# A change to a kernel

A Trainium2 kernel in raw Bass. Each change is traced through the code before it is run; then its result is given, and at the end why.

## The inputs

From the reference program:

~~~python
D_MODEL = 1024
BATCH = 1
SEQ = 1024
DEPTH = 1
DEC_BATCH = 8
DEC_SEQ = 4
PAST_LEN = 1024
PAGE_SIZE = 128
D_MIX = D_MODEL
MLA_HEADS = 8
QK_NOPE_DIM = 64
QK_ROPE_DIM = 32
QK_HEAD_DIM = QK_NOPE_DIM + QK_ROPE_DIM
V_HEAD_DIM = 64
Q_LORA_RANK = 256
KV_LORA_RANK = 128
MLA_WIDTH = MLA_HEADS * V_HEAD_DIM
RET_HEADS = 8
RET_DK = 64
RET_DV = 64
RET_WIDTH = RET_HEADS * RET_DV
RET_CHUNK = 128
ROPE_THETA = 10000.0
QUERY_BLOCK = 128
IN_SIZES = (Q_LORA_RANK, KV_LORA_RANK, QK_ROPE_DIM, RET_HEADS * RET_DK, RET_HEADS * RET_DK, RET_HEADS * RET_DV, RET_WIDTH)
D_IN = sum(IN_SIZES)
PEER_KEYS = 128
PEER_EXPERTS = PEER_KEYS * PEER_KEYS
PEER_HEADS = 8
PEER_QDIM = 256
PEER_TOPK = 16
PEER_BLOCK = 256
EPS = 1e-6
kernel_name = "hymba_mla_retnet_peer_step"
_drawn_inputs = setup_inputs
def setup_inputs(seed: int = 0) -> dict:
    key = jax.random.key(seed)
    ks = jax.random.split(key, 24)
    n_pages = PAST_LEN // PAGE_SIZE
    n_used = DEC_BATCH * n_pages
    n_pool = n_used + n_used // 4
    def nrm(k, shape, scale):
        return jax.random.normal(k, shape, jnp.float32) * scale
    def gain(k, shape):
        return 1.0 + 0.02 * jax.random.normal(k, shape, jnp.float32)
    page_table = jax.random.permutation(ks[0], n_pool)[:n_used].reshape(DEC_BATCH, n_pages).astype(jnp.int32)
    return {
        'x_prompt': nrm(ks[1], (BATCH, SEQ, D_MODEL), 1.0),
        'x_sample': nrm(ks[2], (DEC_BATCH, DEC_SEQ, D_MODEL), 1.0),
        'cache_kv_latent': nrm(ks[3], (DEPTH, n_pool, PAGE_SIZE, KV_LORA_RANK), 1.0),
        'cache_k_rope': nrm(ks[4], (DEPTH, n_pool, PAGE_SIZE, QK_ROPE_DIM), 1.0),
        'state_ret': nrm(ks[5], (DEPTH, DEC_BATCH, RET_HEADS, RET_DK, RET_DV), 0.5),
        'page_table': page_table,
        'attn_norm_w': gain(ks[6], (DEPTH, D_MODEL)),
        'w_in': nrm(ks[7], (DEPTH, D_MODEL, D_IN), D_MODEL ** -0.5),
        'q_a_norm_w': gain(ks[8], (DEPTH, Q_LORA_RANK)),
        'w_uq': nrm(ks[9], (DEPTH, Q_LORA_RANK, MLA_HEADS * QK_HEAD_DIM), Q_LORA_RANK ** -0.5),
        'q_norm_w': gain(ks[10], (DEPTH, QK_HEAD_DIM)),
        'kv_a_norm_w': gain(ks[11], (DEPTH, KV_LORA_RANK)),
        'w_ukv': nrm(ks[12], (DEPTH, KV_LORA_RANK, MLA_HEADS * (QK_NOPE_DIM + V_HEAD_DIM)), KV_LORA_RANK ** -0.5),
        'k_norm_w': gain(ks[13], (DEPTH, QK_HEAD_DIM)),
        'ret_norm_w': gain(ks[14], (DEPTH, RET_WIDTH)),
        'w_o': nrm(ks[15], (DEPTH, D_MIX, D_MODEL), D_MIX ** -0.5),
        'ffn_norm_w': gain(ks[16], (DEPTH, D_MODEL)),
        'w_peer_q': nrm(ks[17], (DEPTH, D_MODEL, PEER_HEADS * PEER_QDIM), D_MODEL ** -0.5),
        'peer_sub_keys1': nrm(ks[18], (DEPTH, PEER_KEYS, PEER_QDIM // 2), (PEER_QDIM // 2) ** -0.5),
        'peer_sub_keys2': nrm(ks[19], (DEPTH, PEER_KEYS, PEER_QDIM // 2), (PEER_QDIM // 2) ** -0.5),
        'peer_u': nrm(ks[20], (DEPTH, PEER_EXPERTS, D_MODEL), D_MODEL ** -0.5),
        'peer_v': nrm(ks[21], (DEPTH, PEER_EXPERTS, D_MODEL), 0.3),
    }
def setup_inputs(seed=0):
    import zlib
    import numpy as np
    out = dict(_drawn_inputs(seed))
    spreads = {}
    factors = {'q_a_norm_w': 8.0,
     'q_norm_w': 7.205,
     'k_norm_w': 8.0,
     'ret_norm_w': 3.692,
     'ffn_norm_w': 2.708}
    for name, (base, spread) in spreads.items():
        noise = np.random.default_rng([zlib.crc32(name.encode()), seed]).standard_normal(out[name].shape)
        drawn = base * np.exp(spread * noise) if base else spread * noise
        out[name] = __import__('jax').numpy.asarray(drawn.astype(out[name].dtype))
    for name, factor in factors.items():
        out[name] = (out[name] * factor).astype(out[name].dtype)
    return out
~~~

## The kernel

This version passes the check below. Parts that the changes do not touch are left out, as marked.

~~~python
from contextlib import ExitStack
import concourse.bass as bass
from concourse import mybir
ALU = mybir.AluOpType
ACT = mybir.ActivationFunctionType
F32 = mybir.dt.float32
I32 = mybir.dt.int32
U32 = mybir.dt.uint32
AX_X = mybir.AxisListType.X
P = 128
D = 1024
DC = D // P
TILES = 8
ST = 32
SEQS, STEPS = 8, 4
PAGES = 8
H = 8
NOPE, ROPE = 64, 32
QK = NOPE + ROPE
QR, KVR = 256, 128
LAT = QR + KVR + ROPE
K = 16
SLOTS = H * K
GROUPS, GS = 4, 32
U_RING, V_RING = 8, 9
PIECE = 256
N_IN, N_LAT, N_O, N_PQ = 10, 2, 4, 8
O_0 = N_IN + N_LAT
# ... lines 29 to 31 left out
B_TILES = (2, 3)
# ... lines 33 to 35 left out
SCALE = QK ** -0.5
LOWEST = -3.0e38
class Steps:
    def __init__(self, eng, sem):
        self.eng, self.sem, self.n, self.last = eng, sem, 0, None
    def done(self, instruction):
        instruction.then_inc(self.sem, 1)
        self.n += 1
        self.last = (self.sem, self.n)
    def raises(self, instruction, sem, value):
        instruction.then_inc(sem, 1)
        self.last = (sem, value)
    def wait(self, behind=0):
        if self.last is None:
            return
        sem, value = self.last
        if behind:
            assert sem is self.sem
            if value > behind:
                self.eng.wait_ge(sem, value - behind)
# ... lines 56 to 85 left out
def in_order(t):
    return S_TILE + 1 if t == TILES else t + (t > S_TILE)
# ... lines 88 to 113 left out
def wide_no(t, j):
    return WIDE_NO[t, j]
def square_no(t, j):
    return SQUARE_NO[t, j]
def over(ap, axis, shape):
    return ap.unsqueeze(axis).to_broadcast(shape)
# ... lines 120 to 126 stand in the diff
                        R_sample):
    with ExitStack() as ctx:
        mix_rows = nc.dram_tensor("mix_rows", (ST, D), F32).ap()
        pair_rows = nc.dram_tensor("pair_rows", (P, D), F32).ap()
        def sb(name, shape, dt=F32):
            return ctx.enter_context(nc.sbuf_tensor(name, shape, dt))
        def sem(name):
            return ctx.enter_context(nc.semaphore(name))
        ps = ctx.enter_context(nc.psum_tensor("ps", [P, 8, 512], F32))
        acc = ps[:, 0:2, :]
        def bank(i, n=P, w=512):
            return ps[0:n, 2 + i, 0:w]
        ident = sb("ident", [P, P])
        attn_wc = sb("attn_wc", [P, DC])
        qa_wc = sb("qa_wc", [P, 2])
        q_wb = sb("q_wb", [P, QK])
        k_wb = sb("k_wb", [P, QK])
        kva_wb = sb("kva_wb", [P, KVR])
# ... lines 145 to 158 stand in the diff
        ss = sb("ss", [P, 4])
        lat = sb("lat", [P, LAT])
        latn = sb("latn", [P, QR + KVR])
        latT = sb("latT", [P, 3, P])
        kT = sb("kT", [P, H, D])
        vN = sb("vN", [P, TILES, 512])
        qT = sb("qT", [P, H, P])
        rq = qT[:, 0:4, :].rearrange("p h q -> p (h q)")
        rk = qT[:, 4:8, :].rearrange("p h q -> p (h q)")
        rv = sb("rv", [P, 512])
        th = sb("th", [P, 512])
        R = sb("R", [P, 4, 64])
        root_x = sb("root_x", [P, 16])
        root_y = sb("root_y", [P, 16])
        root_t = sb("root_t", [P, 16])
        ms8 = sb("ms8", [P, 16])
        mx = sb("mx", [P, H])
        nb = sb("nb", [P, H])
        sums = sb("sums", [P, H])
# ... lines 178 to 185 left out
        place_p = sb("place_p", [P, P])
        place_s = sb("place_s", [ST, P])
        spread = sb("spread", [ST, P])
# ... lines 189 to 197 left out
        kd = arena[:, 3328:3840]
        sqk = xT[:, :, :].rearrange("p c q -> p (c q)")[:, 0:512]
        inT = xT
        inT_s = arena[:, 0:1024].rearrange("p (h i) -> p h i", h=H)
        osq = sqk
        oret = mix[:, 512:1024]
        rqT = mix[:, 0:512].rearrange("p (r q) -> p r q", r=4)
        rkT = mix[:, 512:1024].rearrange("p (r q) -> p r q", r=4)
        scores = arena[:, 0:2048].rearrange("p (b k) -> p b k", b=2)
# ... lines 207 to 216 left out
        codesT = sb("codesT", [P, 2, SLOTS], U32)
        coefT = sb("coefT", [P, 2, GS])
        Z = sb("Z", [P, GS * GS])
        h_cur = sb("h_cur", [P, D])
# ... lines 221 to 229 stand in the diff
                return wbuf[:, b].rearrange("p c n -> p (c n)")
            ring = (u_ring, v_ring)[(b - 2) // 4]
            at = 2 * ((b - 2) % 4)
            return ring[:, at:at + 2, :].rearrange("p a d -> p (a d)")
# ... lines 234 to 255 left out
        BATCH = 4
        spare_k = kT[:, :, 512:1024]
        spare_v = vN[:, 4:8, :].rearrange("p t c -> p (t c)")
        def of_s(t, one, other):
            return one if t == TILES else other
# ... lines 261 to 305 left out
        prob = arena[:, 1152:2180]
        pT = arena[:, 2304:3456]
# ... lines 308 to 314 stand in the diff
            return spare_k[:, 2 * (b % BATCH) + j // 4, (j % 4) * KVR:(j % 4 + 1) * KVR]
        first_in = sem("first_in")
        const_in = sem("const_in")
        const_set = sem("const_set")
        tile_in = sem("tile_in")
# ... lines 320 to 325 left out
        wide_ready = sem("wide_ready")
# ... lines 327 to 330 left out
        lat_stored = sem("lat_stored")
        latT_ps = sem("latT_ps")
        latT_ready = sem("latT_ready")
        th_ready = sem("th_ready")
        rg_ready = sem("rg_ready")
# ... lines 336 to 343 stand in the diff
        kT_ps = sem("kT_ps")
        qT_ready = sem("qT_ready")
        kT_ready = sem("kT_ready")
        rT_ps = sem("rT_ps")
# ... lines 348 to 354 stand in the diff
        scores_ps = sem("scores_ps")
        scores_ready = sem("scores_ready")
# ... lines 357 to 373 left out
        gelu_done = sem("gelu_done")
        coefT_done = sem("coefT_done")
# ... lines 376 to 430 left out
        sT_ready = sem("sT_ready")
# ... lines 432 to 436 left out
        s_pT_b = sem("s_pT_b")
        s_o_ps = sem("s_o_ps")
# ... lines 439 to 445 stand in the diff
        OUT = [4, 4, 4, 2, 2, 2]
        FRONTS = {t: PROJECT + QKV + ATTEND + OUT for t in range(TILES)}
# ... lines 448 to 455 left out
        PEER = [[2, 2], [2, 2], [2, 1], [2, 2], [2, 2], [1, 2], [2, 2], [1, 2], [2, 2]]
        TURN_OVER = 4
        def sites():
            bounds = []
            for t in range(TILES + 1):
                at = (t - 1) * SLOTS + sum(sum(two) for two in PEER[TURN_OVER:])
# ... lines 462 to 471 left out
        class Pace:
            def __init__(self, stretch):
                self.stretch, self.bounds, self.step, self.at = stretch, sites(), 0, 0
            def __call__(self):
                upto = self.bounds[self.step]
# ... lines 477 to 482 left out
        def group_no(t, g):
            return GROUPS * t + g
        block = ctx.enter_context(nc.Block())
        @block.sync
        def _(sp):
# ... lines 488 to 494 stand in the diff
                    sp.dma_start(mix[0:ST], mix_rows).then_inc(s_mix_in, 16)
# ... lines 496 to 502 stand in the diff
                    return
                loaded.add((t, w))
                b, _, held = PIECE_HOME[t, w]
                if held:
                    sp.wait_ge(piece_done, PIECE_AT[held] + 1)
                n = {N_IN: 2 * 768, N_IN + 1: 2 * 512}.get(w, DC * PIECE)
                sp.dma_start(piece_of(t, w)[:, 0:n], weights[w][:, 0:n]).then_inc(w_in_buf[b], 16)
            def store_latents(t, latent, pe, n):
# ... lines 511 to 519 stand in the diff
                    if t in HOSTS and w in (6, 8):
# ... lines 521 to 523 left out
                if t == 0:
                    for w in range(O_0, O_0 + 8):
                        load_piece(0, w)
                if t in GUESTS:
                    load_pair(t)
# ... lines 529 to 553 stand in the diff
                for w in range(O_0 + 2, PQ_0 + 2):
                    load_piece(t, w)
# ... lines 556 to 564 left out
            def load_guest(g):
                sp.wait_ge(dot_done, (g - 2) * SLOTS)
# ... lines 567 to 570 left out
            def load_pair(t):
                sp.wait_ge(piece_done, PIECE_AT[t - 1, PIECES - 1] + 1)
                sp.wait_ge(pair_out, 32 * (GUESTS.index(t) + 1))
# ... lines 574 to 614 left out
            def load_pages_tables(i):
                sp.wait_ge(scores_ready, H * B_TILES[i] + 5)
                sp.dma_start(rpages, rope_pages).then_inc(s_pages_in, 16)
                sp.wait_ge(lat_stored, 32 * (S_TILE + 2))
# ... lines 619 to 621 left out
            def store_states():
# ... lines 623 to 627 left out
                sp.dma_start(mix_rows[:, 512:1024], th[0:ST]).then_inc(s_mix_out, 16)
            load_tile(0)
            for dst, src in ((ident, eye), (attn_wc, attn_w)):
                sp.dma_start(dst[:], src).then_inc(first_in, 16)
            for w in range(2):
# ... lines 633 to 641 stand in the diff
            for w in range(O_0, PIECES):
                load_piece(TILES, w)
                if w == O_0 + 3:
                    store_y(TILES - 2)
            sp.dma_start(R_prompt.rearrange("(r h) k v -> (h k) r v", h=2), R[:]).then_inc(R_stored, 16)
# ... lines 647 to 649 left out
            sp.wait_ge(lat_stored, 32 * (TILES + 1))
# ... lines 651 to 655 left out
        def _(pool):
            pool.iota(iota16[:], [[1, K]], channel_multiplier=0, allow_small_or_imprecise_dtypes=True).then_inc(const_set, 1)
            pool.memset(Z[:], 0.0).then_inc(const_set, 1)
            def u_rows(t, k):
                i = t * SLOTS + k
                if i == 0:
                    pool.wait_ge(first_codes, 1)
                    pool.wait_ge(piece_done, PIECE_AT[0, O_0 + 3] + 1)
                elif i == K:
                    pool.wait_ge(handed, 1)
                elif k % GS == 0:
                    pool.wait_ge(handed, group_no(t, k // GS) + 1)
# ... lines 668 to 673 left out
            def v_rows(t, g, j):
                v = t * SLOTS + g * GS + j
                if v == 0:
                    pool.wait_ge(piece_done, PIECE_AT[0, O_0 + 7] + 1)
                if v >= V_RING:
                    pool.wait_ge(v_done, v - V_RING + 1)
                at = g * GS + (j if t == TILES else (j % 4) * 8 + j // 4)
# ... lines 681 to 697 left out
        def _(pe):
# ... lines 699 to 706 left out
            def v_round(t, g, r):
                if g == 0 and r == 0:
                    set_acc(t)
                if r == 0:
                    pe.wait_ge(Z_ready, group_no(t, g) + 1)
                last = r >= 14 and g == (0 if t == TILES else GROUPS - 1)
                for half in range(2):
                    for j in range(2 * r, 2 * r + 2):
                        c = j % 4
                        v = t * SLOTS + g * GS + j
                        at = (j if t == TILES else 8 * c + j // 4) * GS
# ... lines 718 to 723 left out
            def turn(t, j, src, n):
                if t == TILES and j == 1:
                    pe.wait_ge(s_mix_in, 16)
                else:
                    pe.wait_ge(wide_ready, wide_no(t, j))
# ... lines 729 to 750 left out
            def turn_guest(t):
                pe.wait_ge(g_x_ready, HOSTS.index(t) + 1)
# ... lines 753 to 755 left out
            def guest_piece(t, w):
                if w == 0:
                    pe.wait_ge(g_xT_b, HOSTS.index(t) + 1)
# ... lines 759 to 778 left out
            def project_all(t, n, slots):
# ... lines 780 to 785 left out
                for w in range(N_IN):
# ... lines 787 to 790 left out
                    if t in HOSTS and w == 0:
                        pe.wait_ge(g_xT_a, HOSTS.index(t) + 1)
# ... lines 793 to 813 left out
            def latents(t, n):
                pe.wait_ge(lat_ready, in_order(t) + 1)
# ... lines 816 to 825 left out
            def queries(t, n):
# ... lines 827 to 830 left out
                pe.wait_ge(latT_ready, in_order(t) + 1)
# ... lines 832 to 837 left out
                mm.then_inc(piece_done, 1)
# ... lines 839 to 845 stand in the diff
                for h in range(H):
# ... lines 847 to 853 stand in the diff
            def retention_inner(t, n):
                pe.wait_ge(rT_ready, in_order(t) + 1)
                rqT_, rkT_ = of_s(t, (rqT_s, rkT_s), (rqT, rkT))
                for h in range(H):
                    a = 64 * (h % 2)
                    mm = pe.matmul(ps[0:n, 2 + (0, 5)[h % 2], (h // 2) * P:(h // 2) * P + n],
                                   rkT_[a:a + 64, h // 2, 0:n], rqT_[a:a + 64, h // 2, 0:n], start=True, stop=True)
                mm.then_inc(inner_ps, 1)
# ... lines 862 to 869 stand in the diff
                weights_landed(t, N_IN + 1)
                pe.wait_ge(rotated, in_order(t) + 1)
                uk, uv = ukv_of(t)
                pe.matmul(bank(3), latT[:, 2, :], uk, start=True, stop=True)
                mm = pe.matmul(bank(4), latT[:, 2, :], uv, start=True, stop=True)
# ... lines 875 to 880 stand in the diff
                retention_inner(t, P)
# ... lines 882 to 899 stand in the diff
            def attention(t, s):
                if s < H:
                    if s == 0:
                        pe.wait_ge(o_taken, in_order(t) + 1)
                        pe.wait_ge(qT_ready, t + 1)
                        pe.wait_ge(kT_ready, t + 1)
                    else:
# ... lines 907 to 913 stand in the diff
                    if s >= 2:
# ... lines 915 to 1015 left out
            def batch_softmax(i, slots):
                pe.wait_ge(sT_ready, i + 1)
# ... lines 1018 to 1020 left out
                pe.transpose(ps[:, 5, 304:304 + STEPS], sT[0:STEPS, PAGES].rearrange("p b c -> p (b c)"),
                             ident[0:STEPS, 0:STEPS]).then_inc(s_ps, 1)
# ... lines 1023 to 1026 left out
                pe.transpose(ps[0:STEPS, 5, 0:P], prob[:, 1024:1028], ident[:]).then_inc(s_pT_ps, 1)
# ... lines 1028 to 1040 left out
                pe.transpose(ps[:, 5, 2 * P:3 * P], ol[:, :], ident[:]).then_inc(s_oT_ps, 1)
            def sample_batch(i, slots):
# ... lines 1043 to 1045 left out
                pe.wait_ge(wide_ready, wide_no(t, 1))
# ... lines 1047 to 1064 left out
            def sample_mixer(slots):
                t, n = TILES, ST
                pe.wait_ge(wide_ready, wide_no(S_TILE, 1))
# ... lines 1068 to 1072 left out
                pe.wait_ge(rg_ready, in_order(t) + 1)
# ... lines 1074 to 1078 left out
                pe.transpose(ps[0:64, 4, 0:32], kp2n[0:n, :], ident[0:n, 0:n]).then_inc(s_q_ps, 1)
# ... lines 1080 to 1104 left out
                for h in range(H):
# ... lines 1106 to 1109 left out
                    if h == 0:
                        pe.wait_ge(inner_ready, in_order(t) + 1)
# ... lines 1112 to 1115 left out
                pe.wait_ge(o_taken, in_order(t) + 1)
# ... lines 1117 to 1143 left out
        def _(act):
            own = Steps(act, act_s)
# ... lines 1146 to 1152 stand in the diff
                    act.wait_ge(Zs_set, 1)
                elif group_no(t, g) >= 1:
                    act.wait_ge(v_done, group_no(t, g) * GS)
# ... lines 1156 to 1164 left out
            def put_y(t):
                act.wait_ge(v_done, min((t + 1) * SLOTS, TILES * SLOTS + GS))
# ... lines 1167 to 1190 left out
            def square_sum(src, n, width, at, wide=junk):
                own.wait()
                out = wide if width == D else junk_lat
                return act.activation(out[0:n, 0:width], src, ACT.Square, accum_out=ss[0:n, at:at + 1])
            def norm_in(t, n):
# ... lines 1196 to 1202 stand in the diff
            def norm_guest(g):
                act.wait_ge(g_x_in, 16 * (GUESTS.index(g) + 1))
                own.wait()
                own.raises(act.activation(xT_of(g), x_g.rearrange("p (c q) -> p c q", c=DC), ACT.Square, accum_out=ss[:, 1:2]),
                           squares, square_no(g, 1))
            def guest_turned(t):
                act.wait_ge(g_turned, HOSTS.index(t) + 1)
# ... lines 1210 to 1215 left out
            def take_guest_pieces(t, i):
# ... lines 1217 to 1221 left out
                elif i < 4:
                    if i == 3:
                        act.wait_ge(pair_out, 32 * HOSTS.index(t) + 32)
# ... lines 1225 to 1228 left out
            def lat_squares(t, n):
# ... lines 1230 to 1233 left out
                if t:
                    act.wait_ge(lat_stored, 32 * in_order(t))
# ... lines 1236 to 1272 left out
            def qkv(t):
                own.done(q_squares(t, P))
                if t in B_TILES:
                    act.wait_ge(kv_ps, B_TILES.index(t) + 1)
# ... lines 1277 to 1289 left out
            def retention(t, n, banks):
                act.wait_ge(rT_ps, in_order(t) + 1)
                own.wait()
                rqT_, rkT_ = of_s(t, (rqT_s, rkT_s), (rqT, rkT))
                if t == TILES:
# ... lines 1295 to 1301 stand in the diff
                    w = (t + 1) * P
                    own.raises(act.activation(scores[:, s % 2, 0:w], scores[:, s % 2, 0:w], ACT.Exp, bias=nb[:, s:s + 1],
                                              scale=SCALE, accum_out=sums[:, s:s + 1]), prob_ready, H * t + s + 1)
# ... lines 1305 to 1437 left out
            def batch_softmax(i, slots):
# ... lines 1439 to 1447 left out
                act.wait_ge(y_stored, 16 * (B_TILES[i] - 1))
                own.raises(act.activation(pT[:, 0:512], ps[:, 6, :], ACT.Copy), s_pT_a, i + 1)
                slots()
            def sample_batch(i, slots):
                first, end = BATCH * i, BATCH * (i + 1)
                act.wait_ge(y_stored, 16 * (B_TILES[i] - 1))
                if B_TILES[i] in HOSTS:
                    act.wait_ge(pair_out, 32 * (HOSTS.index(B_TILES[i]) + 1))
# ... lines 1456 to 1501 left out
        def _(dve):
            own = Steps(dve, vec)
            def do(instruction_of, *args, behind=0, **kwargs):
                own.wait(behind)
                own.done(instruction_of(*args, **kwargs))
            def do_signal(sem_, value, instruction_of, *args, behind=0, **kwargs):
                own.wait(behind)
                own.raises(instruction_of(*args, **kwargs), sem_, value)
# ... lines 1510 to 1517 left out
            def make_coefs(t, g):
                at = slice(g * GS, (g + 1) * GS)
# ... lines 1520 to 1527 stand in the diff
                u = u_ring[:, i % U_RING, :]
                dve.tensor_tensor_reduce(u, u, xn[:, t % 2], 1.0, 0.0, ALU.mult, ALU.add,
                                         dots[:, k:k + 1]).then_inc(dot_done, 1)
# ... lines 1531 to 1537 left out
            def hand_numbers(t, g):
                if t >= 2 and g == 0:
                    dve.wait_ge(v_done, SLOTS * (t - 1))
                at = slice(g * GS, (g + 1) * GS)
                do_signal(handed, group_no(t, g) + 1, dve.transpose, codesT[:, t % 2, at], codes[:, t % 2, at])
            def hand_sample():
# ... lines 1544 to 1550 left out
                dve.wait_ge(v_done, SLOTS * (t - 1))
# ... lines 1552 to 1559 left out
            def norm_in(t, n):
                dve.wait_ge(squares, square_no(t, 1))
                at = of_s(t, 1, 0)
# ... lines 1563 to 1573 left out
            def rotate(dst, src, cos, sin, tmp, shape, signal=None):
                half = shape[-1] // 2
# ... lines 1576 to 1582 left out
            def heads(ap, d=64):
                return ap.rearrange("p (h d) -> p h d", d=d)
            def half(ap, a):
                return ap.rearrange("p (r a) d -> p a r d", a=2)[:, a]
            def rotate_retention(t, n, w, b, dst, signal=None):
                if t in GUESTS:
                    dve.wait_ge(pair_in, 16 * (GUESTS.index(t) + 1))
# ... lines 1590 to 1598 left out
            def latents(t, n):
# ... lines 1600 to 1603 left out
                if t:
                    dve.wait_ge(lat_stored, 32 * in_order(t))
# ... lines 1606 to 1608 left out
            def latents_turned(t, n):
                dve.wait_ge(latT_ps, in_order(t) + 1)
# ... lines 1611 to 1624 left out
            def rotated_key(dst, n):
                rows = rope_s if n == ST else rope_t
                do(dve.tensor_tensor, kpw[0:n], lat[0:n, QR + KVR:], k_wb[0:n, NOPE:], ALU.mult)
                rotate(dst.unsqueeze(1), kpw[0:n].unsqueeze(1), rows[0:n, 0:32].unsqueeze(1),
# ... lines 1629 to 1634 stand in the diff
                do(dve.tensor_reduce, ms8[:, 8:16], heads(sqk), AX_X, ALU.add)
                do(dve.tensor_scalar, ms8[:, 8:16], ms8[:, 8:16], ss[:, 3:4], None, ALU.add)
                do(dve.tensor_scalar, root_x[:, 0:16], ms8[:], 1.0 / QK, EPS, ALU.mult, ALU.add)
# ... lines 1638 to 1662 left out
            def group_root(o):
# ... lines 1664 to 1666 left out
                do(dve.tensor_tensor, heads(o), heads(o), over(root_y[0:n, 0:8], 2, [n, H, 64]), ALU.mult)
            def group_gate(o):
                do(dve.tensor_tensor, o, o, ret_wb[:], ALU.mult)
# ... lines 1670 to 1696 stand in the diff
                    dve.wait_ge(probT_ps, H * t + h + 1)
# ... lines 1698 to 1702 left out
                if s == H + 1:
                    dve.wait_ge(pv_ps, H * (t + 1))
                    do(dve.reciprocal, sums[:], sums[:])
                    do_signal(wide_ready, wide_no(t, 1), dve.tensor_tensor, heads(mix[:, 0:512]), heads(bank(4)),
# ... lines 1707 to 1713 stand in the diff
                dve.wait_ge(piece_done, PIECE_AT[t, O_0 + 3] + 1)
                do_signal(h_ready, t + 1, dve.tensor_tensor, resid[0:n, 512:], resid[0:n, 512:], bank(3, n), ALU.add)
            def norm_ffn(t, n):
# ... lines 1717 to 1727 stand in the diff
                    do(dve.max, values[:, 0:8], src, behind=i)
                for values, indices, src, copy in sets:
                    do(dve.max_index, indices[:, 0:8], values[:, 0:8], src, behind=b)
# ... lines 1731 to 1796 left out
            def project(t, n, slots):
                def head_before(h):
# ... lines 1799 to 1805 stand in the diff
                    dve.wait_ge(g_turned, HOSTS.index(t) + 1)
                    do_signal(g_xT_a, HOSTS.index(t) + 1, dve.tensor_tensor, xT_of(t + 1)[:, 0:4], heads(bank(2), P),
                              over(attn_wc[:, 0:4], 2, [P, 4, P]), ALU.mult)
# ... lines 1809 to 1812 left out
                if t == 0:
                    dve.wait_ge(const_in, 16 * N_CONST)
# ... lines 1815 to 1833 left out
            def gate(t, n):
                dve.wait_ge(th_ready, in_order(t) + 1)
# ... lines 1836 to 1841 left out
            def prompt_front(t, slots):
                project(t, P, slots)
                qkv(t, slots)
                slots()
# ... lines 1846 to 1852 stand in the diff
                slots()
# ... lines 1854 to 1894 left out
            def sample_retention(slots):
                t, n = TILES, ST
                dve.wait_ge(inner_ps, in_order(t) + 1)
# ... lines 1898 to 1928 left out
                dve.wait_ge(o_ps, in_order(t) + 1)
# ... lines 1930 to 1936 left out
            def pages_keys(b):
# ... lines 1938 to 1941 left out
                raw, k3, tmp = (heads(a, ROPE) for a in (raw_rows[b % BATCH], kp, kpt))
# ... lines 1943 to 1946 left out
            def key_sums(b, slots):
                c = b % BATCH
                for j in range(PAGES + 1):
# ... lines 1950 to 1954 left out
                    do_signal(kn_taken, m + 1, dve.tensor_reduce, ss_k[0:n, c, j * 8:(j + 1) * 8], heads(sqn[m % 2][0:n, :]), AX_X, ALU.add)
                pages = ss_k[:, c, 0:64].rearrange("p (j h) -> p j h", j=PAGES)
# ... lines 1957 to 1962 stand in the diff
                ry = root_s[1].rearrange("p (b c) -> p b c", b=BATCH)
# ... lines 1964 to 1969 left out
            def batch_softmax(i, slots):
# ... lines 1971 to 1979 left out
                dve.wait_ge(y_stored, 16 * (B_TILES[i] - 1))
# ... lines 1981 to 2054 left out
def shape_constants():
    import numpy as np
    f = np.float32
    def rope(pos, width):
        half = width // 2
        inv = (f(10000.0) ** (-np.arange(half, dtype=f) / f(half))).astype(f)
        ang = pos.astype(f)[:, None] * inv[None, :]
        c, s = np.cos(ang).astype(f), np.sin(ang).astype(f)
        return np.concatenate([c, c, -s, s], 1)
# ... lines 2064 to 2071 stand in the diff
        i = np.arange(c, dtype=f)
        diff = i[None, :] - i[:, None]
        return np.where(diff[None] >= 0, np.exp(lg[:, None, None] * np.maximum(diff, 0)[None]), 0).astype(f)
# ... lines 2075 to 2079 left out
    same = (seq[:, None] == np.arange(SEQS)[None, :]).astype(f)
    within = inner(STEPS)
    s_in = np.zeros((ST, H, ST), f)
    for b in range(SEQS):
# ... lines 2084 to 2091 stand in the diff
        s_same=same, eye=np.eye(P),
        place_rows=np.eye(P)[:, [32 * (i % 4) + i // 4 for i in range(P)]],
        place_new=np.array([[float(i // 32 == n % 4 and i % 32 == n // 4) for i in range(P)] for n in range(ST)]),
        spread_new=np.tile(np.eye(ST), (1, 4)),
    )
    return {k: np.ascontiguousarray(v, dtype=f) for k, v in out.items()}
def kernel(x_prompt, x_sample, cache_kv_latent, cache_k_rope, state_ret, page_table, attn_norm_w, w_in,
# ... lines 2099 to 2117 left out
    ins = dict(
# ... lines 2119 to 2125 left out
        ret_w=np.asarray(ret_norm_w)[0], ffn_w=np.asarray(ffn_norm_w)[0],
# ... lines 2127 to 2145 left out
~~~

## The check

Each version is built for the chip and then run in the instruction-level simulator with its race detector on. The run must end, and the outputs must be finite and agree with the reference within bounds. A version can fail by a data race, a semaphore race, a deadlock, NaN or inf, wrong values, a read of memory that it has not written, or a refusal by the build. The simulator fills memory that was never written with NaN and refuses most reads of bytes that still belong to an earlier tile.

## Change 1, to the kernel above

~~~diff
--- before.py
+++ after.py
@@ -120,7 +120,7 @@
 def hybrid_decoder_step(nc, x_prompt, x_sample, cache_latent, cache_rope, state, page_table,
                         attn_w, weights, qa_w, q_w, kva_w, w_ukT, k_w, ret_w,
                         ffn_w, keys1T, keys2T, up_rows, down_rows,
-                        rope_rows, rope_pages, mask_rows, mask_new, decay_in, decay_cross, decay_k,
+                        rope_rows, rope_pages, causal_rows, mask_new, upto_rows, decay_out, decay_k,
                         decay_state, s_decay_in, s_decay_cross, s_decay_k, s_decay_state, s_same,
                         eye, place_rows, place_new, spread_new,
                         y_prompt, y_sample, lat_prompt, pe_prompt, R_prompt, lat_sample, pe_sample,
@@ -145,14 +145,17 @@
         ret_wb = sb("ret_wb", [P, 512])
         k1T = sb("k1T", [P, P])
         k2T = sb("k2T", [P, P])
-        dec_cross = sb("dec_cross", [P, H])
+        dec_out = sb("dec_out", [P, H])
+        causal = sb("causal", [P, P])
+        upto = sb("upto", [P, P])
+        none = causal[:, 0:1]
         dec_k = sb("dec_k", [P, H])
         dec_state = sb("dec_state", [P, 4])
         iota16 = sb("iota16", [P, K])
         ptab = sb("ptab", [1, SEQS * PAGES], I32)
         resid = sb("resid", [P, D])
         rope_t = sb("rope_t", [P, 192])
-        table = sb("table", [P, D])
+        ffn_wb = sb("ffn_wb", [P, D])
         wbuf = sb("wbuf", [P, 2, DC, PIECE])
         xT = sb("xT", [P, DC, P])
         mix = sb("mix", [P, D])
@@ -221,9 +224,6 @@
         codes = sb("codes", [P, 2, SLOTS], U32)
         gates = sb("gates", [P, 2, SLOTS])
         dots = sb("dots", [P, SLOTS])
-        gelus = sb("gelus", [P, SLOTS])
-        coefs = sb("coefs", [P, SLOTS])
-        dec_in = table[:, :].rearrange("p (h i) -> p h i", h=H)
         def piece_of(t, w):
             b = PIECE_HOME[t, w][0]
             if b < 2:
@@ -308,7 +308,7 @@
         sqn = [pT[:, 0:512], pT[:, 512:1024]]
         ss_k = arena[:, 3456:3744].rearrange("p (b c) -> p b c", b=BATCH)
         kpw8 = arena[:, 3744:4000]
-        root_s = (table[:, 0:288], table[:, 288:576], table[:, 576:864])
+        root_s = (lat[:, 0:288], latn[:, 0:288], th[:, 0:288])
         mla_s = qflat[0:ST, 0:512]
         Zs = kT[:, 0]
         def page(b, j):
@@ -336,8 +336,6 @@
         rotated = sem("rotated")
         kd_ready = sem("kd_ready")
         raw_ready = sem("raw_ready")
-        mask_in = sem("mask_in")
-        ffn_in = sem("ffn_in")
         v_ready = sem("v_ready")
         qk_ready = sem("qk_ready")
         qT_ps = sem("qT_ps")
@@ -348,7 +346,7 @@
         rT_ready = sem("rT_ready")
         inner_ps = sem("inner_ps")
         inner_ready = sem("inner_ready")
-        cross_ps = sem("cross_ps")
+        state_ps = sem("state_ps")
         R_ready = sem("R_ready")
         o_ps = sem("o_ps")
         o_taken = sem("o_taken")
@@ -439,7 +437,7 @@
         s_o = sem("s_o")
         s_oT_ps = sem("s_oT_ps")
         s_oT = sem("s_oT")
-        N_CONST = 14
+        N_CONST = 17
         PROJECT = [3, 3, 4, 4, 3, 3]
         QKV = [3, 2, 3, 3, 2, 2]
         ATTEND = [4] * H + [5, 5]
@@ -488,7 +486,6 @@
             def load_tile(t):
                 if t:
                     sp.wait_ge(h_moved, t)
-                    sp.wait_ge(wide_ready, wide_no(t - 1, 2))
                 if t == TILES:
                     sp.dma_start(resid[0:ST], x_sample).then_inc(tile_in, 16)
                     sp.wait_ge(s_mix_out, 16 * 2)
@@ -496,7 +493,6 @@
                     return
                 sp.dma_start(resid[:], x_prompt[t * P:(t + 1) * P, :]).then_inc(tile_in, 16)
                 sp.dma_start(rope_t[:], rope_rows[t * P:(t + 1) * P, :]).then_inc(tile_in, 16)
-                sp.dma_start(table[:], decay_in).then_inc(tile_in, 16)
             loaded = set()
             def load_piece(t, w):
                 if (t, w) in loaded:
@@ -511,9 +507,6 @@
                 sp.wait_ge(lat_ready, in_order(t) + 1)
                 sp.dma_start(latent, latn[0:n, QR:QR + KVR]).then_inc(lat_stored, 16)
                 sp.dma_start(pe, lat[0:n, QR + KVR:LAT]).then_inc(lat_stored, 16)
-            def load_mask(t):
-                sp.wait_ge(inner_ready, in_order(t) + 1)
-                sp.dma_start(table[:, 0:(t + 1) * P], mask_rows[:, (TILES - 1 - t) * P:TILES * P]).then_inc(mask_in, 16)
             def front(t):
                 for w in range(N_IN if t in GUESTS else 0 if t else 2, O_0):
                     load_piece(t, w)
@@ -529,25 +522,15 @@
                 if t >= 2:
                     store_y(t - 2)
                 store_latents(t, lat_prompt[t * P:(t + 1) * P, :], pe_prompt[t * P:(t + 1) * P, :], P)
-                load_mask(t)
                 if t == S_TILE:
                     load_piece(TILES, N_IN)
                     store_latents(TILES, lat_sample, pe_sample, ST)
                 if t in B_TILES:
                     load_pages_tables(B_TILES.index(t))
                 load_piece(t, O_0)
-                if t == B_TILES[0]:
-                    load_piece(t, O_0 + 1)
-                if t in B_TILES:
-                    sp.wait_ge(sT_ready, B_TILES.index(t) + 1)
-                    sp.dma_start(table[:], ffn_w.partition_broadcast(P)).then_inc(ffn_in, 16)
-                if t != B_TILES[0]:
-                    load_piece(t, O_0 + 1)
+                load_piece(t, O_0 + 1)
                 if t == S_TILE:
                     store_states()
-                if t not in B_TILES:
-                    sp.wait_ge(scores_ready, H * (t + 1))
-                    sp.dma_start(table[:], ffn_w.partition_broadcast(P)).then_inc(ffn_in, 16)
                 if t == B_TILES[-1]:
                     sp.wait_ge(s_mla_taken, 1)
                     sp.dma_start(mix_rows[:, 0:512], mla_s).then_inc(s_mix_out, 16)
@@ -633,9 +616,10 @@
                 load_piece(0, w)
             for dst, src in ((kva_wb, kva_w.partition_broadcast(P)), (qa_wc, qa_w),
                              (q_wb, q_w.partition_broadcast(P)), (k_wb, k_w.partition_broadcast(P)),
-                             (ret_wb, ret_w.partition_broadcast(P)), (dec_cross, decay_cross), (dec_k, decay_k),
+                             (ret_wb, ret_w.partition_broadcast(P)), (dec_out, decay_out), (dec_k, decay_k),
                              (dec_state, decay_state), (k1T, keys1T), (k2T, keys2T), (ptab, page_table),
-                             (place_p, place_rows), (place_s, place_new), (spread, spread_new)):
+                             (place_p, place_rows), (place_s, place_new), (spread, spread_new),
+                             (causal, causal_rows), (upto, upto_rows), (ffn_wb, ffn_w.partition_broadcast(P))):
                 sp.dma_start(dst[:], src).then_inc(const_in, 16)
             for t in range(TILES):
                 front(t)
@@ -839,7 +823,6 @@
             def heads_turn(t):
                 pe.wait_ge(qk_ready, t + 1)
                 pe.wait_ge(inner_ready, in_order(t) + 1)
-                pe.wait_ge(R_ready, t + 2)
                 for h in range(H):
                     mm = pe.transpose(ps[0:QK, 2 + (0, 5)[h // 4], (h % 4) * P:(h % 4 + 1) * P], qbuf[:, h, :], ident[:])
                 mm.then_inc(qT_ps, 1)
@@ -847,7 +830,7 @@
                     mm = pe.transpose(ps[0:QK, 2 + (3, 4)[h // 4], (h % 4) * P:(h % 4 + 1) * P], kbuf[:, h, :], ident[:])
                 mm.then_inc(kT_ps, 1)
             def retention_turn(t, n, banks):
-                for src, b in zip((rq, rk), banks):
+                for src, b in zip((rq, of_s(t, rk, kd)), banks):
                     for r in range(4):
                         mm = pe.transpose(ps[:, 2 + b, r * P:r * P + n], src[0:n, r * P:(r + 1) * P], ident[0:n, 0:n])
                 mm.then_inc(rT_ps, 1)
@@ -862,8 +845,11 @@
             def retention_out(t, n):
                 pe.wait_ge(inner_ready, in_order(t) + 1)
                 for h in range(H):
-                    mm = pe.matmul(ps[0:n, 3, h * 64:(h + 1) * 64], (inT if n == P else inT_s)[0:n, h, 0:n], rv[0:n, h * 64:(h + 1) * 64],
-                                   start=True, stop=True)
+                    a, out = 64 * (h % 2), ps[0:n, 3, h * 64:(h + 1) * 64]
+                    mm = pe.matmul(out, (inT if n == P else inT_s)[0:n, h, 0:n], rv[0:n, h * 64:(h + 1) * 64],
+                                   start=True, stop=(t == TILES))
+                    if t < TILES:
+                        mm = pe.matmul(out, rqT[a:a + 64, h // 2, :], R[a:a + 64, h // 2, :], start=False, stop=True)
                 mm.then_inc(o_ps, 1)
             def qkv_and_retention(t, slots):
                 queries(t, P)
@@ -875,6 +861,7 @@
                 mm.then_inc(kv_ps if t in B_TILES else piece_done, 1)
                 slots()
                 pe.wait_ge(rg_ready, in_order(t) + 1)
+                pe.wait_ge(kd_ready, t + 1)
                 retention_turn(t, P, (5, 0))
                 slots()
                 slots()
@@ -882,18 +869,13 @@
                 slots()
                 pe.wait_ge(raw_ready, t + 1)
                 pe.wait_ge(v_ready, t + 1)
-                pe.wait_ge(R_ready, t + 1)
-                pe.wait_ge(kd_ready, t + 1)
                 for h in range(H):
                     a = 64 * (h % 2)
-                    pe.matmul(ps[:, 4 + h % 2, (h // 2) * 64:(h // 2 + 1) * 64], rqT[a:a + 64, h // 2, :], R[a:a + 64, h // 2, :],
-                              start=True, stop=True)
-                for h in range(H):
-                    a = 64 * (h % 2)
-                    mm = pe.matmul(ps[a:a + 64, 6, (h // 2) * 64:(h // 2 + 1) * 64], kd[:, h * 64:(h + 1) * 64],
+                    mm = pe.matmul(ps[a:a + 64, 4, (h // 2) * 64:(h // 2 + 1) * 64], kd[:, h * 64:(h + 1) * 64],
                                    rv[:, h * 64:(h + 1) * 64], start=True, stop=True)
-                mm.then_inc(cross_ps, 1)
-                slots()
+                mm.then_inc(state_ps, 1)
+                slots()
+                pe.wait_ge(R_ready, 2 * t + 1)
                 retention_out(t, P)
                 heads_turn(t)
                 slots()
@@ -907,7 +889,8 @@
                         pe.wait_ge(scores_ready, H * t + s)
                     for c in range(0, (t + 1) * P, 512):
                         e = min(c + 512, (t + 1) * P)
-                        mm = pe.matmul(ps[:, 2 + c // 512, 0:e - c], qT[0:QK, s, :], kT[0:QK, s, c:e], start=True, stop=True)
+                        mm = pe.matmul(ps[:, 2 + c // 512, 0:e - c], qT[0:QK, s, :], kT[0:QK, s, c:e], start=True, stop=(e <= t * P))
+                    mm = pe.matmul(ps[:, 2 + t // 4, (t % 4) * P:(t % 4 + 1) * P], ident[:], causal[:], start=False, stop=True)
                     mm.then_inc(scores_ps, 1)
                 if 1 <= s <= H:
                     pe.wait_ge(prob_ready, H * t + s)
@@ -1146,7 +1129,7 @@
             def gelu(t, g):
                 act.wait_ge(dot_done, t * SLOTS + (g + 1) * GS)
                 at = slice(g * GS, (g + 1) * GS)
-                act.activation(gelus[:, at], dots[:, at], ACT.Gelu).then_inc(gelu_done, 1)
+                act.activation(dots[:, at], dots[:, at], ACT.Gelu).then_inc(gelu_done, 1)
             def make_Z(t, g):
                 act.wait_ge(coefT_done, group_no(t, g) + 1)
                 if t == TILES:
@@ -1196,7 +1179,7 @@
                 if t == TILES:
                     act.wait_ge(s_const_in, 16 * 9)
                 else:
-                    act.wait_ge(tile_in, 48 * (t + 1))
+                    act.wait_ge(tile_in, 32 * (t + 1))
                     if t >= 3:
                         act.wait_ge(y_stored, 16 * (t - 2))
                 own.raises(square_sum(of_s(t, x_s, resid)[0:n, :], n, D, of_s(t, 1, 0), of_s(t, xn_s, junk)), squares, square_no(t, 1))
@@ -1295,7 +1278,7 @@
                     act.wait_ge(acc_set, S_TILE)
                 src = [ps[:, 2 + b, :].rearrange("p (r q) -> p r q", r=4)[:, :, 0:n] for b in banks]
                 own.done(act.activation(rqT_[:, :, 0:n], src[0], ACT.Copy))
-                own.raises(act.activation(rkT_[:, :, 0:n], src[1], ACT.Copy, scale=0.125), rT_ready, in_order(t) + 1)
+                own.raises(act.activation(rkT_[:, :, 0:n], src[1], ACT.Copy, scale=of_s(t, 0.125, 1.0)), rT_ready, in_order(t) + 1)
             def attention(t, s):
                 if s < H:
                     act.wait_ge(scores_ready, H * t + s + 1)
@@ -1520,8 +1503,8 @@
                 dve.wait_ge(gelu_done, group_no(t, g) + 1)
                 if group_no(t, g) >= 2:
                     dve.wait_ge(Z_ready, group_no(t, g) - 1)
-                do(dve.tensor_tensor, coefs[:, at], gelus[:, at], gates[:, t % 2, at], ALU.mult)
-                do_signal(coefT_done, group_no(t, g) + 1, dve.transpose, coefT[:, g % 2], coefs[:, at])
+                do(dve.tensor_tensor, dots[:, at], dots[:, at], gates[:, t % 2, at], ALU.mult)
+                do_signal(coefT_done, group_no(t, g) + 1, dve.transpose, coefT[:, g % 2], dots[:, at])
             def dot(t, k):
                 i = t * SLOTS + k
                 dve.wait_ge(u_in[i % U_RING], 16 * (i // U_RING + 1))
@@ -1629,6 +1612,8 @@
                        rows[0:n, 32:64].unsqueeze(1), sqq[0:n, 512:544].unsqueeze(1), [n, 1, 32])
             def qkv(t, slots):
                 do_signal(kd_ready, t + 1, dve.tensor_tensor, heads(kd), heads(rk[:]), over(dec_k[:], 2, [P, H, 64]), ALU.mult)
+                if t:
+                    do_signal(R_ready, 2 * t + 1, dve.tensor_tensor, R[:], R[:], over(dec_state[:], 2, [P, 4, 64]), ALU.mult)
                 slots()
                 dve.wait_ge(squares, square_no(t, 3))
                 do(dve.tensor_reduce, ms8[:, 0:8], heads(sqq, QK), AX_X, ALU.add)
@@ -1670,27 +1655,20 @@
                 do(dve.tensor_tensor, o, o, th[:], ALU.mult)
             def retention_decay(t):
                 dve.wait_ge(inner_ps, in_order(t) + 1)
-                do(dve.tensor_tensor, half(inT, 0), heads(bank(0), P), half(dec_in, 0), ALU.mult)
-                do_signal(inner_ready, in_order(t) + 1, dve.tensor_tensor, half(inT, 1), heads(bank(5), P), half(dec_in, 1), ALU.mult)
-            def retention_state(t):
-                dve.wait_ge(cross_ps, t + 1)
-                for a in range(2):
-                    do(dve.tensor_tensor, half(heads(oret), a), heads(bank(2 + a, P, 256)),
-                       over(dec_cross[:].rearrange("p (r a) -> p a r", a=2)[:, a], 2, [P, 4, 64]), ALU.mult)
-                do(dve.tensor_tensor, R[:], R[:], over(dec_state[:], 2, [P, 4, 64]), ALU.mult)
-                do_signal(R_ready, t + 2, dve.tensor_tensor, R[:], R[:], heads(bank(4, P, 256)), ALU.add)
+                do(dve.tensor_tensor, half(inT, 0), heads(bank(0), P), over(upto[:], 1, [P, 4, P]), ALU.mult)
+                do_signal(inner_ready, in_order(t) + 1, dve.tensor_tensor, half(inT, 1), heads(bank(5), P), over(upto[:], 1, [P, 4, P]), ALU.mult)
             def retention_sum(t):
                 dve.wait_ge(o_ps, in_order(t) + 1)
-                do_signal(o_taken, in_order(t) + 1, dve.tensor_tensor, oret, bank(1), oret, ALU.add)
+                do_signal(o_taken, in_order(t) + 1, dve.tensor_tensor, heads(oret), heads(bank(1)), over(dec_out[:], 2, [P, H, 64]), ALU.mult)
+                dve.wait_ge(state_ps, t + 1)
+                do_signal(R_ready, 2 * t + 2, dve.tensor_tensor, R[:], R[:], heads(bank(2, P, 256)), ALU.add)
             def attention(t, s):
-                if s == 0:
-                    dve.wait_ge(mask_in, 16 * (t + 1))
                 if s < H:
                     dve.wait_ge(scores_ps, H * t + s + 1)
                     own.wait()
                     w = (t + 1) * P
-                    own.done(dve.tensor_tensor_reduce(scores[:, s % 2, 0:w], ps[:, 2:4, :].rearrange("p a b -> p (a b)")[:, 0:w], table[:, 0:w],
-                       1.0, LOWEST, ALU.add, ALU.max, mx[:, s:s + 1]))
+                    raw = ps[:, 2:4, :].rearrange("p a b -> p (a b)")[:, 0:w]
+                    own.done(dve.tensor_tensor_reduce(scores[:, s % 2, 0:w], raw, none[:, 0:1].to_broadcast([P, w]), 1.0, LOWEST, ALU.add, ALU.max, mx[:, s:s + 1]))
                     do_signal(scores_ready, H * t + s + 1, dve.tensor_scalar, nb[:, s:s + 1], mx[:, s:s + 1], -SCALE, None, ALU.mult)
                 if 1 <= s <= H and t >= 4:
                     h = s - 1
@@ -1707,7 +1685,7 @@
                               over(sums[:], 2, [P, H, 64]), ALU.mult)
             def out(t, n, slots):
                 if t == TILES:
-                    dve.wait_ge(tile_in, 48 * TILES + 16)
+                    dve.wait_ge(tile_in, 32 * TILES + 16)
                 dve.wait_ge(piece_done, PIECE_AT[t, O_0 + 1] + 1)
                 do(dve.tensor_tensor, resid[0:n, 0:512], resid[0:n, 0:512], bank(2, n), ALU.add)
                 slots()
@@ -1717,11 +1695,10 @@
                 dve.wait_ge(squares, square_no(t, 4))
                 do(dve.tensor_scalar, root_x[0:n, 0:1], ss[0:n, 0:1], 1.0 / D, EPS, ALU.mult, ALU.add)
                 root(n, 1)
-                dve.wait_ge(ffn_in, 16 * min(t + 1, TILES))
                 if t in HOSTS:
                     dve.wait_ge(pair_out, 32 * (HOSTS.index(t) + 1))
                 do_signal(wide_ready, wide_no(t, 2), dve.scalar_tensor_tensor, out=xn[0:n, t % 2], in0=resid[0:n],
-                          scalar=root_y[0:n, 0:1], in1=table[0:n], op0=ALU.mult, op1=ALU.mult)
+                          scalar=root_y[0:n, 0:1], in1=ffn_wb[0:n], op0=ALU.mult, op1=ALU.mult)
             def top16(sets):
                 b = len(sets) - 1
                 for i, (values, indices, src, copy) in enumerate(sets):
@@ -1799,7 +1776,7 @@
                     if t:
                         peer(t - 1, h, P, lambda: None)
                 if t in GUESTS:
-                    dve.wait_ge(tile_in, 48 * (t + 1))
+                    dve.wait_ge(tile_in, 32 * (t + 1))
                 else:
                     turned_copy(t, 0, n, attn_wc)
                 if t in HOSTS:
@@ -1846,7 +1823,6 @@
                 keys(t)
                 slots()
                 retention_decay(t)
-                retention_state(t)
                 slots()
                 retention_sum(t)
                 keys_turned(t)
@@ -1957,6 +1933,7 @@
                 do(dve.tensor_tensor, pages, pages, over(ss_raw[:, b % 2], 2, [P, PAGES, H]), ALU.add)
             def scores_scaled(i):
                 new = ss_k[0:STEPS, :, 64:72]
+                dve.wait_ge(lat_stored, 32 * (in_order(B_TILES[i]) + 1))
                 do(dve.tensor_tensor, new, new, ss_new[0:STEPS, 32 * i:32 * i + 32].rearrange("p (b h) -> p b h", b=BATCH), ALU.add)
                 do(dve.tensor_scalar, root_s[0][:], ss_k.rearrange("p b c -> p (b c)"), 1.0 / QK, EPS, ALU.mult, ALU.add)
                 root(P, 288, root_s)
@@ -2064,8 +2041,8 @@
     pos = np.concatenate([np.arange(TILES * P), TILES * P + np.tile(np.arange(STEPS), SEQS)])
     rope_rows = np.concatenate([rope(pos, ROPE), rope(pos, 64)], 1)
     rope_pages = rope(np.arange(PAGES * P), ROPE).reshape(PAGES, P, 64).transpose(1, 0, 2)
-    q, c = np.arange(P)[:, None], np.arange((2 * TILES - 1) * P)[None, :]
-    mask_rows = np.where(c - (TILES - 1) * P <= q, 0.0, -1e30).astype(f)
+    q, c = np.arange(P)[:, None], np.arange(P)[None, :]
+    causal_rows = np.where(c <= q, 0.0, -1e30).astype(f)
     mask_new = np.where(np.arange(STEPS)[None, :] <= (np.arange(P) % STEPS)[:, None], 0.0, -1e30).astype(f)
     lg = np.log1p(-np.power(f(2.0), f(-5.0) - np.arange(H, dtype=f))).astype(f)
     def inner(c):
@@ -2084,8 +2061,8 @@
         r = slice(b * STEPS, (b + 1) * STEPS)
         s_in[r, :, r] = within.transpose(1, 0, 2)
     out = dict(
-        rope_rows=rope_rows, rope_pages=rope_pages, mask_rows=mask_rows, mask_new=mask_new,
-        decay_in=inner(P).transpose(1, 0, 2), decay_cross=np.exp(lg[None] * (i[:, None] + 1)),
+        rope_rows=rope_rows, rope_pages=rope_pages, causal_rows=causal_rows, mask_new=mask_new,
+        upto_rows=(q <= c), decay_out=np.exp(lg[None] * (i[:, None] + 1 - P)),
         decay_k=np.exp(lg[None] * (P - 1 - i[:, None])) * f(0.125), decay_state=pairs(np.exp(lg * P)),
         s_decay_in=s_in.reshape(ST, H * ST), s_decay_cross=np.exp(lg[None, :, None] * (s[:, None, None] + 1)) * same[:, None, :],
         s_decay_k=np.exp(lg[None] * (STEPS - 1 - s[:, None])) * f(0.125), s_decay_state=pairs(np.exp(lg * STEPS)),
~~~

### Trace

1. Hunks in order.
- Arguments: `mask_rows`, `decay_in`, `decay_cross` become `causal_rows`, `upto_rows`, `decay_out`.
- SBUF: adds `causal`, `upto`, view `none`; `dec_out` replaces `dec_cross`; `ffn_wb` replaces `table`; `gelus`, `coefs` and `dec_in` go.
- `root_s` moves to 288 columns of `lat`, `latn`, `th`.
- Semaphores: `mask_in`, `ffn_in` go; `cross_ps` becomes `state_ps`; `N_CONST` 14 to 17.
- SP: `load_tile` loses a `wide_ready` wait and one DMA; mask and ffn loads go; three constants are added.
- PE: `heads_turn` loses an `R_ready` wait; `retention_turn` transposes `kd`; `retention_out` accumulates the cross term in `ps` bank 3; state product goes to bank 4; attention adds `causal` through `ident`.
- ACT: gelu in place; `tile_in` 32 per tile; rkT scale 1.0 for prompt tiles.
- DVE: `make_coefs` in place; R scaled early; new `retention_sum`; attention adds `none`; `scores_scaled` waits on `lat_stored`.
- Host constants follow.

2. Retention algebra. `kd` is k times 0.125·g^(127-j), so ACT's scale of 1.0 is right. `upto_rows=(q <= c)` has key j on the partition and query i on the column, hence j<=i. `decay_out` is g^(i-127). Product: 0.125·g^(i-j). Cross: R·g^128·g^(i-127) = g^(i+1). State: R·g^128 + kd^T v, as before. Largest factor: head 0 has g = 0.96875, and g^-127 is near 56. No overflow; the values agree.

3. `R_ready` counts. The old code needed 1 at t=0 and raised 2 in tile 0, so an initial increment exists in omitted lines. New: t=0 waits 1, and the sum makes 2. t=1: the scale makes 3, PE waits 2·1+1=3, the sum makes 4. t=7: scale 15, wait 15, sum 16. Each is one increment. The scale for t overwrites R after `retention_out(t-1)` read it, because DVE passed `o_ps` for t-1. Closed.

4. Does PE deadlock at the moved `kd_ready`? `kd` is DVE's first operation in `qkv(t)` and reads `rk`, which DVE itself rotates. PE needs nothing from DVE's later work there. `kd` is not overwritten before its transpose and state product. No cycle.

5. Accumulation in bank 3. Per head: inT matmul `start=True, stop=False`, then rqT·R `start=False` on the same 64 columns, before the next head's start. The start clears the bits of the entire bank (the Trainium skill, PSUM page), but no earlier head still needs to accumulate. Row tiles: rows 0-63 and 64-127 both write bank 3 for alternating heads, and the same page reports a collision for different row tiles of one tiling mode. Between any two half-height matmuls stands a full 128-row one, which uses both row groups and is itself an overlapping writer; matmuls start and finish in program order (TensorE page). Two half tiles are never adjacent. A small residual risk.

6. `rqT` is `mix[:,0:512]`, now read later, up to `o_ps`. The next visible write is at `s == H+1` after `pv_ps`. `oret` shares bytes with `rkT`; it is written after `o_ps`, later on PE than `retention_inner`. Closed.

7. Bank 4 for the state. `heads_turn` writes banks 2, 7, 5, 6, so dropping `R_ready` there exposes nothing: banks 2 and 7 are covered by `inner_ready`, and 5 and 6 by `raw_ready`, `v_ready`. DVE reads bank 4 after `o_taken`, so `o_taken` does not cover it. Attention s=0 writes only banks 2 and 3; from s=1 PE waits `scores_ready`, which DVE raises after `own.wait()` on R_ready 2t+2. Closed there.

8. Mask. t=0: one chunk 0:128, then `causal` on bank 2 columns 0:128. t=3: chunk 0:512, mask on 384:512. t=4: chunk 0 has e=512<=512, stop; chunk 1 is bank 3 columns 0:128, mask at 2+1, column 0. t=7: bank 3, 384:512. Bits are set by the chunk, so the mask adds. Columns ahead of the last 128 in the final chunk never see `stop=True`; the PSUM page says that on hardware that flag has no effect and partial sums may be read. `ident.T @ causal` leaves query on the partition. Finite -1e30 gives exp 0. Likely closed.

9. `none` is column 0 of `causal`: 0<=q always, so 0.0 in all rows. The reduce has one PSUM and one stride-0 SBUF input. Legal, and neutral in value.

10. Constants: the list counts 14 + 3 = 17. DVE waits `16 * N_CONST` at t=0; PE reads `causal` after `kT_ready`, whose work follows that. `ffn_wb` is read by DVE alone in the shown lines. `tile_in`: two DMAs a tile, 32(t+1), then 32·8+16. The sums agree. SBUF: `gelus` and `coefs` give back 1024 bytes, `causal` and `upto` take 1024.

11. In-place `dots`. ACT writes group g after `dot_done`; DVE waits `gelu_done`, multiplies, then transposes after `own.wait()`. The next tile's dot into those columns comes on DVE after that group's coefficients; the wait of a following `do` covers the transpose. Other groups are other columns. Closed, as far as the omitted peer order shows.

12. `root_s` in `lat`, `latn`, `th`. Latent stores read latn 256:384, overlapping 0:288; the `pe` store reads lat 384:416, no overlap. The added wait is 32·(in_order+1), the full count through this tile's two DMAs, and SP issues that store without needing DVE's later work. `load_pages_tables` at tile 2 needs 32·(S_TILE+2), so the sample's store is issued by then.

13. Is `th` still needed when scratch lands there? `th` gates `oret`, the right half of `mix`. The batch's PE work waits `wide_no(t, 1)`, which signals `mix` complete, so the gate precedes it. `th[0:ST]` also feeds the `mix_rows` DMA in tile S_TILE. The value of S_TILE and the wait before ACT's next `th` write are left out; if S_TILE is 1, tile 2's own gate write already had to follow that DMA. Next-tile writers of `lat` and `th` follow DVE through `wide_ready` and PE.

14. Removed `wide_ready(t-1, 2)` in `load_tile`. It guarded `table`, but `norm_ffn` also reads `resid` in the instruction that raises it. Remaining guard: `h_moved`. Does `h_moved` follow that read? Its raising line is left out. `TURN_OVER = 4` ends the previous tile's slots inside the PEER steps, beyond the xn transpose that waits `wide_no(t, 2)`; a move placed there is ordered behind the read through PE. A move directly after `h_ready` would not be. The printed lines do not settle it.

15. Removed SP waits (`inner_ready`, `scores_ready`, `sT_ready`): pieces keep their `held` waits, and pages keep `scores_ready` H·B+5. The final `R_prompt` store now rests on `h_moved` 8 from `load_tile(TILES)`, which follows tile 7's attention and so R_ready 16. Closed.

16. Weighing. No certain fault is found. The riskiest new access is the `resid` load under `h_moved` alone, a possible race whose deciding line is omitted; next is `th` as scratch, closed by `wide_no(t, 1)`. Arithmetic, counts and banks hold, so the forecast is a pass, with a data race as the main alternative.

Verdict before the run: it passes the check (chance of passing: 71 in 100).

### Result

The version failed with a data race.

~~~text
PsumBankConflict: PSUM bank conflict (core 0): PE WRITE(ps) and the earlier PE WRITE(ps) both use PSUM bank 3, partitions 0-31, and nothing orders them: the earlier instruction is PE instruction #123 and engine PE is only synchronized with PE instructions through #113. PSUM collision: two Tensor Engine matmuls from different row tiles (stationary operands at SBUF partitions 0 and 64, tiling mode 64x128) write the same PSUM bank quadrant (partitions 0-127 and 0-127) without ordering. The PE array runs different row tiles of one tiling mode concurrently; on trn2 this is NRT error 1004 (PSUM_COLLISION) at 4 or more fp32 columns per matmul and silently wrong sums at 1-2 columns.
Prior Instruction I-11035 :  PE Matmult out=[dt.float32@ps_set+1536:[[4096, 128], [1, 64]]] in=[dt.float32@R_set:[[256, 64], [1, 64]], dt.float32@mix_set:[[1024, 64], [1, 128]]] start_tensor_calc=False stop_tensor_calc=True tile_size=(64, 128) tile_position=(0, 0) 
Current Instruction I-11037 :  PE Matmult out=[dt.float32@ps_set+1600:[[4096, 128], [1, 64]]] in=[dt.float32@R_set+16384:[[256, 64], [1, 64]], dt.float32@mix_set+65536:[[1024, 64], [1, 128]]] start_tensor_calc=False stop_tensor_calc=True tile_size=(64, 128) tile_position=(64, 0) 
~~~

## Trying a fix

Step 5 names this hazard: I-11035 and I-11037 are the `rqT`·`R` products of heads 0 and 1, row tiles 0 and 64, both in bank 3. A repair must give each row tile its own bank; odd heads can take the unused half of bank 4.

~~~diff
--- before.py
+++ after.py
@@ -846,5 +846,7 @@
                 pe.wait_ge(inner_ready, in_order(t) + 1)
                 for h in range(H):
-                    a, out = 64 * (h % 2), ps[0:n, 3, h * 64:(h + 1) * 64]
+                    a = 64 * (h % 2)
+                    b, c = (3, h * 64) if t == TILES else (3 + h % 2, 256 * (h % 2) + (h // 2) * 64)
+                    out = ps[0:n, b, c:c + 64]
                     mm = pe.matmul(out, (inT if n == P else inT_s)[0:n, h, 0:n], rv[0:n, h * 64:(h + 1) * 64],
                                    start=True, stop=(t == TILES))
@@ -1660,5 +1662,8 @@
             def retention_sum(t):
                 dve.wait_ge(o_ps, in_order(t) + 1)
-                do_signal(o_taken, in_order(t) + 1, dve.tensor_tensor, heads(oret), heads(bank(1)), over(dec_out[:], 2, [P, H, 64]), ALU.mult)
+                dec = dec_out[:].rearrange("p (r a) -> p a r", a=2)
+                do(dve.tensor_tensor, half(heads(oret), 0), heads(ps[:, 3, 0:256]), over(dec[:, 0], 2, [P, 4, 64]), ALU.mult)
+                do_signal(o_taken, in_order(t) + 1, dve.tensor_tensor, half(heads(oret), 1), heads(ps[:, 4, 256:512]),
+                          over(dec[:, 1], 2, [P, 4, 64]), ALU.mult)
                 dve.wait_ge(state_ps, t + 1)
                 do_signal(R_ready, 2 * t + 2, dve.tensor_tensor, R[:], R[:], heads(bank(2, P, 256)), ALU.add)
~~~

Of the `rqT`·`R` products in `retention_out`, row tile 0 now writes only bank 3 and row tile 64 only bank 4. The state keeps columns 0:256 of bank 4; a later start clears bits, not its data, and DVE reads that bank only after `o_ps`. `o_taken` follows both reads. The sample layout is unchanged. Remaining risks are faults hidden so far: the `resid` load under `h_moved`, scratch in `th`, and the partly stopped score group. A pass is more likely than not. Chance of passing: 72 in 100.

The patched version failed with a data race.

~~~text
RaceCondition: Single-core race (core 0)
READ(resid) without proper synchronization with prior op WRITE(resid) that updates tile_in to 48, but this READ only waited on tile_in >= 32. The prior op is SDMA packets on HWDGE queue of SP (qSPDynamicHW) engines 0,1,2,3,4,5,6,7,8,9,10,11,12,13,14,15 (#43 on engine 0).
Prior Instruction I-107 :  SP DMACopy wait:S[h_moved]>=1 out=[dt.float32@resid_set:[[1024, 128], [1, 1024]]] in=[dt.float32@x_prompt_set+131072:[[1024, 128], [1, 1024]]] queue=qSPDynamicHW mode=Copy oob_is_err=True cce_op=AluOpType.bypass single_packet=False ant_dge_precooked=True  update:S[tile_in]+=16
[cut]
~~~

### A second try, on top of the first

The bank conflict of the first message is gone; this run shows a second fault that it hid, the one left open by step 14. I-107 is tile 1's load of `resid`. It waits only for `h_moved` >= 1 and brings `tile_in` to 48. The READ(resid) had waited for 32, tile 0's two DMAs, and nothing puts that read ahead of the load. The reader's own line is cut; likely it is the `scalar_tensor_tensor` in `norm_ffn`, with `in0=resid[0:n]`. Its completion raises `wide_ready` to `wide_no(t, 2)`, and DVE waits for `squares` at `square_no(t, 4)` first, so that count likely covers the square sum as well. The change deleted SP's wait for it in `load_tile` as if it guarded `table` alone. A repair has to order the load behind that read; restoring the wait does so.

~~~diff
--- before.py
+++ after.py
@@ -487,4 +487,5 @@
                 if t:
                     sp.wait_ge(h_moved, t)
+                    sp.wait_ge(wide_ready, wide_no(t - 1, 2))
                 if t == TILES:
                     sp.dma_start(resid[0:ST], x_sample).then_inc(tile_in, 16)
~~~

The load of each tile now follows the last normalizing read of `resid`, as in the passing kernel, with the same count at the same place on SP. No deadlock is expected, since the change only removed other SP waits. It also orders the final `R_prompt` store behind tile 7's `R_ready`. Hidden faults may remain: `root_s` in `th` against left-out accesses, and reads of score columns whose last matmul has no stop. A pass is likelier than not. Chance of passing: 73 in 100.

The patched version passed the check.

The pass confirms both mends together: the bank split, which the second run had already left standing, and the restored wait. It was not run on a chip. Both cure their fault; what is given up is loading `resid` before `norm_ffn` signals `xn`, one line of the change. That `norm_ffn` holds the racing read was a guess: the message's line for the reader is cut, and the line that raises `h_moved` is left out. "A repair must give each row tile its own bank" is stricter than the rule: a semaphore wait that orders the two row tiles' writes would also do.

## Why change 1 failed

The first fault is a row-tile collision. The rule is on the Trainium skill's PSUM page: different row tiles may not write one bank at the same time, and software must order them. The full-height `inT` matmul between them does not count as that ordering for the check. The version before the change complied, since its cross products went to `ps[:, 4 + h % 2, ...]`, one bank per row tile.

The second fault is a buffer overwritten while a read of it is still unordered. A load into `resid` must be ordered after every read of the tile before, and `h_moved` alone does not give that. Before the change, SP's wait for `wide_no(t - 1, 2)` together with the one for `h_moved` did.

On a chip, back-to-back unordered writes from two row tiles of one tiling mode into one PSUM bank quadrant raise error 1004 at 4 or more fp32 columns per matmul, and give silently wrong sums at 1-2 columns. Whether a full-height matmul in between keeps them apart was not run.

The trace in hindsight. Step 5 went wrong. It found the two row tiles in bank 3, then reasoned them away with "Two half tiles are never adjacent." and left "A small residual risk." It assumed that an intervening 128-row matmul orders its neighbours. The TensorE page's program order had to be weighed against the PSUM page, which leaves the ordering of row tiles to software.

The printed code gave the clue: the removed lines used `4 + h % 2`, and `retention_inner` still uses `(0, 5)[h % 2]`, one bank per row tile each time. The new `out` lost that split.

Step 16 ranked the `resid` load and the `th` scratch as the risks instead, and its "Arithmetic, counts and banks hold" is false for bank 3.

Step 14's suspicion of the `resid` load was right: once the banks were split, the check reported that race, and the patched version, with the wait for `wide_no(t - 1, 2)` back, passes. The step rightly left the question open, but a removed wait whose replacement cannot be traced deserved more weight than a forecast of 71 gave it.

To carry over. When a change moves matmuls of different row tiles of one tiling mode (here operands that start at partitions 0 and 64) into one PSUM bank quadrant, check that each row tile keeps its own bank or that a wait or an explicit drain orders their writes; do not count a full-height matmul in between as the ordering the checker asks for. When a wait is removed together with the buffer it seemed to guard, list every other buffer that the same wait protected.
